# A change to a kernel

A Trainium2 kernel in Tile. Each change is traced through the code before it is run; then its result is given, and at the end why.

## The inputs

From the reference program:

~~~python
D_MODEL = 2048
BATCH = 1
SEQ = 512
DEPTH = 1
RMS_EPS = 1e-6
PLE_DIM = 256
SSD_HEAD_DIM = 64
SSD_INNER = D_MODEL
SSD_HEADS = SSD_INNER // SSD_HEAD_DIM
SSD_GROUPS = 4
SSD_STATE = 128
SSD_BC = SSD_GROUPS * SSD_STATE
SSD_CHUNK = 256
CONV_K = 4
CONV_CH = SSD_INNER + 2 * SSD_BC
POOL_WINDOWS = (2, 4, 8, 16)
POOL_WIDTH = D_MODEL
POOL_GROUPS = len(POOL_WINDOWS)
POOL_GROUP_W = POOL_WIDTH // POOL_GROUPS
ATTN_PATTERNS = ((128, 1), (512, 4), (2048, 16))
ATTN_HEAD_DIM = 128
ATTN_HEADS_PER_GROUP = 4
ATTN_HEADS = ATTN_HEADS_PER_GROUP * len(ATTN_PATTERNS)
ATTN_QKV_W = ATTN_HEADS * ATTN_HEAD_DIM
ATTN_OUT = ATTN_HEADS_PER_GROUP * ATTN_HEAD_DIM
ATTN_BLOCK = 128
N_BRANCHES = 3
IN_SIZES = (SSD_INNER, CONV_CH, SSD_HEADS,
            POOL_WIDTH, POOL_WIDTH,
            ATTN_QKV_W, ATTN_QKV_W, ATTN_QKV_W,
            ATTN_OUT,
            N_BRANCHES * D_MODEL)
N_IN = sum(IN_SIZES)
IN_SPLITS = tuple(int(s) for s in np.cumsum(IN_SIZES)[:-1])
~~~

The reference program's inputs, by name, type and shape:

~~~text
x: float32 [1, 512, 2048]
p: float32 [1, 1, 512, 256]
norm_g: float32 [1, 2048]
w_in: float32 [1, 2048, 20512]
conv_w: float32 [1, 4, 3072]
conv_b: float32 [1, 3072]
dt_bias: float32 [1, 32]
a_log: float32 [1, 32]
d_skip: float32 [1, 32]
ssd_norm_g: float32 [1, 2048]
w_br_ssd: float32 [1, 2048, 2048]
pool_w: float32 [1, 4, 512, 512]
pool_scale: float32 [1, 2048]
w_br_pool: float32 [1, 2048, 2048]
q_norm_g: float32 [1, 128]
k_norm_g: float32 [1, 128]
w_br_attn: float32 [1, 512, 2048]
w_out: float32 [1, 2048, 2048]
ple_norm_g: float32 [1, 2048]
w_ple_gate: float32 [1, 2048, 2048]
w_ple_proj: float32 [1, 256, 2048]
~~~

## The kernel

This version passes the check below. Parts that the changes do not touch are left out, as marked.

~~~python
from collections import deque
from contextlib import ExitStack
import concourse.bass as bass
import concourse.tile as tile
from concourse import mybir
from concourse.masks import make_identity
from concourse._compat import with_exitstack
F32 = mybir.dt.float32
F32R = mybir.dt.float32r
AF = mybir.ActivationFunctionType
ALU = mybir.AluOpType
AX = mybir.AxisListType
PSUM = bass.MemoryType.PSUM
DRAM = bass.MemoryType.DRAM
L = 512
D = 2048
NT = 52
EPS = 1e-6
NEG = -3e38
SCALE = 128.0 ** -0.5
Z_SSD, XBC, BM, CM, DT = 0, 2048, 4096, 4608, 5120
U_POOL, Z_POOL, QO, KO, VO, Z_ATT, GATES = 5152, 7200, 9248, 10784, 12320, 13856, 14368
# ... lines 23 to 25 left out
def hybrid_kernel(ctx: ExitStack, tc: tile.TileContext, x, p, norm_g, w_in, conv_w, conv_b, dt_bias, a_log,
# ... lines 27 to 29 left out
    V, A, G, PE = nc.vector, nc.scalar, nc.gpsimd, nc.tensor
    x, out = x[0], out[0]
    p, w_in, conv_w = p[0, 0], w_in[0], conv_w[0]
    w_br_ssd, pool_w, w_br_pool, w_br_attn = w_br_ssd[0], pool_w[0], w_br_pool[0], w_br_attn[0]
    w_out, w_ple_gate, w_ple_proj = w_out[0], w_ple_gate[0], w_ple_proj[0]
    const = ctx.enter_context(tc.tile_pool(name="const", bufs=1))
    big = ctx.enter_context(tc.tile_pool(name="big", bufs=2))
    wp = ctx.enter_context(tc.tile_pool(name="wp", bufs=3))
    psum = ctx.enter_context(tc.tile_pool(name="psum", bufs=3, space=PSUM))
    dram = ctx.enter_context(tc.tile_pool(name="dram", bufs=1, space=DRAM))
    held = {"stack": ctx.enter_context(ExitStack())}
    held["tp"] = held["stack"].enter_context(tc.tile_pool(name="tp", bufs=NT))
    def swap(name, as_=None):
        held["stack"].close()
        held["stack"] = ctx.enter_context(ExitStack())
        if name == "tp":
            held["tp"] = held["stack"].enter_context(tc.tile_pool(name="tq", bufs=NT))
        else:
            held["sp"] = held["stack"].enter_context(tc.tile_pool(name="sp", bufs=1))
    ctx.enter_context(tc.manual_schedule())
    def T(name="t", dtype=F32):
        return held["tp"].tile([128, L], dtype, name=name, tag="t")
    def PS():
        return psum.tile([128, L], F32, name="ps", tag="s", bufs=2)
    def PG():
# ... lines 55 to 61 stand in the diff
            try:
                next(q[0])
                return
            except StopIteration:
                q.popleft()
    def tick():
# ... lines 68 to 75 stand in the diff
            yield
    plan, raws, parts = [], {}, {}
    state = {"dma": 0, "split": 0}
    EARLY = 6
    def load(n):
        while state["dma"] <= n and state["dma"] < len(plan):
            if callable(plan[state["dma"]]):
                if "sp" not in held:
                    return
                plan[state["dma"]]("load")
            else:
                src, k, c = plan[state["dma"]]
                t = wp.tile([128, k, c], F32, name="raw", tag="raw", bufs=3)
                nc.sync.dma_start(out=t, in_=src.rearrange("(k p) c -> p k c", p=128))
                raws[state["dma"]] = t
            state["dma"] += 1
    def split(n):
        while state["split"] <= n and state["split"] < len(plan):
            i = state["split"]
            if callable(plan[i]) and "sp" not in held:
# ... lines 96 to 101 stand in the diff
                _, k, c = plan[i]
            if c == 32:
                hl = wp.tile([128, k, 2 * c], F32R, name="hi", tag="hi")
                A.copy(hl[:, :, 0:c], r)
                V.tensor_sub(hl[:, :, c:], r, hl[:, :, 0:c].bitcast(F32))
                parts[i] = hl
            else:
# ... lines 109 to 114 stand in the diff
                plan[i]("done")
            state["split"] += 1
            load(i + 3)
    jobs = []
    def product(ps, lh, ll, rh, rl, first, last):
        PE.matmul(ps, lhsT=lh, rhs=rh, start=first, stop=False)
        PE.matmul(ps, lhsT=lh, rhs=rl, start=False, stop=False)
        PE.matmul(ps, lhsT=ll, rhs=rh, start=False, stop=last)
    def job_a(w, c0, kn, xk, evac, pre=None, post=None):
        es = []
        for e in range(kn // 2):
            plan.append((w[e * 256:(e + 1) * 256, c0:c0 + L], 2, L))
            es.append(len(plan) - 1)
        def run():
            ps = {}
            for e, idx in enumerate(es):
                split(idx + (1 if idx < 4 else 2))
                hi, lo = parts.pop(idx)
                for t in range(4):
                    if e == 0:
                        ps[t] = PG()
                    for k in range(2):
                        kt = 2 * e + k
                        xh, xl = xk(kt, t)
                        product(ps[t], xh, xl, hi[:, k], lo[:, k], kt == 0, kt == kn - 1)
                if e == len(es) - 1:
                    for t in range(4):
                        evac(t, ps[t])
                    if post:
                        post()
                tick()
        jobs.append((pre, run))
    def job_b(w, c0, kn, xk, evac, pre=None, post=None, tiles=2):
        es = []
        for e in range(kn // 4):
            plan.append((w[e * 512:(e + 1) * 512, c0:c0 + tiles * 128], 4, tiles * 128))
            es.append(len(plan) - 1)
        def run():
            ps = {}
            for e, idx in enumerate(es):
                split(idx + 2)
                hi, lo = parts.pop(idx)
                for n in range(tiles):
                    if e == 0:
                        ps[n] = PG()
                    for k in range(4):
                        kt = 4 * e + k
                        xh, xl = xk(kt)
                        product(ps[n], hi[:, k, rows(n)], lo[:, k, rows(n)], xh, xl, kt == 0, kt == kn - 1)
                if e == len(es) - 1:
                    for n in range(tiles):
                        evac(n, ps[n])
                    if post:
                        post()
                tick()
        jobs.append((pre, run))
    def hook(f):
        jobs.append((f, lambda: None))
# ... lines 173 to 180 left out
    def make_left():
        sp = held["sp"]
        for n in ("S1", "S2", "S3", "S4"):
            SC[n] = tuple(sp.tile([128, 8, 256], F32R, name=n + "hl"[i], tag=n + "hl"[i]) for i in range(2))
        def part(i, name):
            return HT[i][:, 8 * (name[2] == "2") + q0:8 * (name[2] == "2") + q0 + 4,
                         256 * (name[1] == "2"):256 * (name[1] == "2") + 256].bitcast(F32)
        for q0 in (0, 4):
# ... lines 189 to 205 stand in the diff
            r = e * 256 + (1024 if n in "cd" else 0)
            c = c0 + (L if n in "bd" else 0)
            return w_in[r:r + 256, c:c + L].rearrange("(k p) c -> p k c", p=128)
        def fetch(n, e, small):
            if small:
                t = held["sp"].tile([128, 2, L], F32, name="rs", tag="rs", bufs=2)
            else:
                t = wp.tile([128, 2, L], F32, name="raw", tag="raw", bufs=3)
# ... lines 214 to 246 stand in the diff
        passes.append([(entry("a", e, (("a", False),)), entry("T2", e, (("b", True), ("d", False))),
                        entry("T3", e, ())) for e in range(4)])
# ... lines 249 to 277 stand in the diff
        def run():
            for es, names in zip(passes, lefts):
                for e in range(4):
                    for idx, name in zip(es[e], names):
                        split(idx + 2)
                        hi, lo = parts.pop(idx)
                        if e == 0:
                            ps[name] = ps.pop("L11") if name == "L12" else [PG(), PG()]
                        for t in range(2):
                            for k in range(2):
                                kt = 2 * e + k
                                xh, xl = left(name, kt, t)
                                first, last = e == 0 and k == 0 and name != "L12", e == 3 and k == 1
# ... lines 291 to 297 left out
    ident = const.tile([128, 128], F32, name="ident")
    make_identity(nc, ident)
    cols = const.tile([128, 188], F32, name="cols")
    SG, PSC, PLG, CB, QK, CW, DSK = 0, 16, 32, 48, 72, 76, 172
# ... lines 302 to 308 left out
    ss16, rt16 = sm(16), sm(16)
    ss16b, rt16b = sm(16), sm(16)
    scr16, scr16b = sm(16), sm(16)
    def rsqrt(dst, src, tmp, inv_n):
        V.tensor_scalar(src, src, inv_n, EPS, op0=ALU.mult, op1=ALU.add)
# ... lines 314 to 319 left out
    def split_to(hi, lo, src):
        A.copy(hi, src)
        V.tensor_sub(lo, src, hi.bitcast(F32))
    def split_scaled(hi, lo, ps, col):
        A.activation(hi, ps, AF.Identity, scale=col)
        V.scalar_tensor_tensor(lo, ps, col, hi.bitcast(F32), op0=ALU.mult, op1=ALU.subtract)
# ... lines 326 to 341 left out
    def load_columns():
        va, vb = T("va"), T("vb")
        V.memset(va[0:80, 0:128], 0.0)
        for o, ap, n in ((SG, ssd_norm_g, 16), (PSC, pool_scale, 16), (PLG, ple_norm_g, 16), (CB, conv_b, 24),
                         (QK, q_norm_g, 1), (QK + 1, k_norm_g, 1)):
            G.dma_start(out=va[o:o + n, 0:128], in_=ap[0].rearrange("(r c) -> r c", c=128))
        G.dma_start(out=vb[0:96, 0:128], in_=conv_w.rearrange("k (r c) -> (k r) c", c=128))
# ... lines 349 to 356 stand in the diff
        V.tensor_copy(cols[:, 0:76], ps[:, 0:76])
        V.tensor_copy(cols[:, CW:CW + 96], ps[:, 128:224])
        V.tensor_mul(cols[:, QK + 2:QK + 3], cols[:, QK:QK + 1], cols[:, QK + 1:QK + 2])
    def col(o):
        return cols[:, o:o + 1]
# ... lines 362 to 368 stand in the diff
            PE.matmul(ps[:, 0:128], lhsT=ident, rhs=ident, start=True, stop=True)
    def start():
        grow = T("grow")
        nc.sync.dma_start(out=grow[0:4], in_=norm_g.rearrange("o (r c) -> (o r) c", c=L))
        pt = load_p()
        load(0)
# ... lines 375 to 385 left out
        for kt in range(2):
            ps = PS()
            for t in range(4):
                c = (t % 2) * 256 + kt * 128
                PE.transpose(ps[:, rows(t)], pt[t // 2][:, c:c + 128], ident)
            pT[kt] = T("ph", F32R), T("pl", F32R)
            split_to(*pT[kt], ps)
        split(0)
        g_rows(0)
        g_rows(1)
        for j in range(2, 4):
# ... lines 397 to 402 stand in the diff
            A.activation(sq, xt[t][j], AF.Square, accum_out=ss16[:, 4 * t + j:4 * t + j + 1])
    def x_scale(t):
        V.tensor_reduce(rt16b[:, t:t + 1], ss16[:, 4 * t:4 * t + 4], axis=AX.X, op=ALU.add)
        rsqrt(rt16[:, t:t + 1], rt16b[:, t:t + 1], scr16[:, t:t + 1], 1.0 / D)
        for j in range(4):
            if j >= 2:
                G.tensor_scalar(xt[t][j], xt[t][j], rt16[:, t:t + 1], 1.0, op0=ALU.mult, op1=ALU.mult)
# ... lines 410 to 437 left out
    def hk(kt):
        return HT[0][:, kt], HT[1][:, kt]
    def hkt(kt, t):
        return HT[0][:, kt, rows(t)], HT[1][:, kt, rows(t)]
    def ple_evac(j):
        def f(t, ps):
            o = T("ple")
            if t % 4:
                V.tensor_copy(o, ps)
            else:
                A.copy(o, ps)
            nc.sync.dma_start(out=ple_d[rows(t), j * L:(j + 1) * L], in_=o)
        return f
    hook(start)
    hook(lambda: (x_sq(0), split(1), x_scale(0), x_sq(1)))
    hook(lambda: tasks.append(x_norm()))
# ... lines 454 to 478 stand in the diff
        m = T("mask")
        masks["t"] = m
        G.memset(m, 0.0)
        G.affine_select(out=m[:, 0:128], in_=m[:, 0:128], compare_op=ALU.is_ge, fill=NEG, base=0,
                        pattern=[[1, 128]], channel_multiplier=-1)
        G.affine_select(out=m[:, 128:256], in_=m[:, 128:256], compare_op=ALU.is_ge, fill=NEG, base=0,
                        pattern=[[-1, 128]], channel_multiplier=1)
        G.affine_select(out=m[:, 256:384], in_=m[:, 256:384], compare_op=ALU.is_ge, fill=NEG, base=0,
                        pattern=[[-1, 128]], channel_multiplier=1)
        v = m[:, 384:388]
        V.tensor_reduce(v, ident.rearrange("q (a c) -> q c a", c=4), axis=AX.X, op=ALU.max)
# ... lines 490 to 503 stand in the diff
            qv = raw[t].rearrange("q (h d) -> q h d", h=4)
            V.tensor_mul(qv, qv, rt[:, 4 * t:4 * t + 4][:, :, None].to_broadcast([128, 4, 128]))
        yield
        yield
        r = DIL[gi]
        for h in range(4):
            ps = PS()
# ... lines 511 to 517 left out
            if is_k:
                A.activation(ov, iv, AF.Identity, scale=col(QK + 2))
            else:
                A.copy(ov, iv)
# ... lines 522 to 529 stand in the diff
            oo[gi, h] = T("o")
        for b in range(4):
            wide = gi == 0 and b > 0
            kw = 256 if wide else 128
            nh = L // kw
            k0 = (b - 1) * 128 if wide else b * 128
# ... lines 536 to 543 left out
            for z in range(4 // nh):
# ... lines 545 to 550 left out
                ev = e.rearrange("q (h k) -> q h k", h=nh)
# ... lines 552 to 581 left out
            for h in range(4):
                if gi == 0:
                    ov, iv = oo[gi, h][:, rows(b)], ps[:, rows(h)]
                else:
                    ov, iv = oo[gi, h].rearrange("q (i r) -> q r i", r=4)[:, b], ps[:, rows(h)]
                if h % 2:
                    V.tensor_copy(ov, iv)
# ... lines 589 to 596 stand in the diff
    st_more = const.tile([128, 64], F32, name="st_more")
# ... lines 598 to 635 stand in the diff
        for gi in range(3):
            r = DIL[gi]
            for s in range(2):
                ps = PS()
                for b in range(4):
                    PE.transpose(ps[0:4, rows(b)], stat[gi][s][:, 4 * b:4 * b + 4], ident)
                o = T("st")
# ... lines 643 to 652 left out
        for gi in range(3):
# ... lines 654 to 658 left out
        V.tensor_add(z[0:4], z[0:4], rw[1, 1][0:4])
        V.tensor_add(z[0:4], z[0:4], rw[2, 1][0:4])
        for i in range(4):
            V.reciprocal(z[0:4, rows(i)], z[0:4, rows(i)])
            yield
        for gi in range(3):
            V.tensor_mul(rw[gi, 0][0:4], rw[gi, 0][0:4], z[0:4])
# ... lines 666 to 696 stand in the diff
    def dt_prep():
        d0 = T("dt0")
        dts["bias"], dts["a"] = d0[:, 0:32], d0[:, 32:64]
        dts["d0"] = d0
        for o, ap in ((0, dt_bias), (32, a_log)):
            nc.sync.dma_start(out=d0[:, o:o + 32], in_=row_bcast(ap, 32))
        A.activation(dts["a"], dts["a"], AF.Exp)
        c = T("tri")
        dts["c"] = c
        G.memset(c, 1.0)
# ... lines 707 to 718 stand in the diff
        dec, etot, t1, t2 = (d2[:, rows(i)] for i in range(4))
        t3, t4 = d0[:, rows(1)], d0[:, rows(2)]
        dts.update(dt=dt, acum=acum, ea=ea, dec=dec, etot=etot)
        yield
        yield
        ps = PS()
        for c in range(4):
            PE.transpose(ps[:, c * 64:c * 64 + 64], o[0:64, rows(c)], ident[0:64, 0:64])
        cv = lambda a: a.rearrange("q (c h) -> q c h", c=4)
        bc = lambda a: a[:, None, :].to_broadcast([128, 4, 32])
        pv = ps[:, 0:256].rearrange("q (c s h) -> q c s h", c=4, s=2)
        V.tensor_tensor(cv(t1), pv[:, :, 0], bc(dts["bias"]), op=ALU.add)
        V.tensor_tensor(cv(t1), pv[:, :, 1], cv(t1), op=ALU.add)
        V.scalar_tensor_tensor(t2, t1, -1.0, t1, op0=ALU.mult, op1=ALU.max)
        A.activation(t2, t2, AF.Exp, scale=-1.0)
        yield
        V.tensor_scalar(t3, t2, 2.0, None, op0=ALU.add)
# ... lines 736 to 743 left out
        V.scalar_tensor_tensor(t4, t4, 1.0, t2, op0=ALU.add, op1=ALU.mult)
        V.tensor_scalar(t1, t1, 0.0, None, op0=ALU.max)
        V.scalar_tensor_tensor(dt, t4, 2.0, t1, op0=ALU.mult, op1=ALU.add)
# ... lines 747 to 749 left out
        ps = PS()
# ... lines 751 to 759 left out
        ps = PS()
        PE.transpose(ps[:, 0:128], acum, ident)
        PE.transpose(ps[:, 128:256], ea, ident)
        V.tensor_copy(t1, ps[:, 0:128])
        V.tensor_copy(t2, ps[:, 128:256])
# ... lines 765 to 772 stand in the diff
            for c in range(4):
                PE.transpose(ps[:, rows(c)], bt[:, rows(c)], ident)
            btok[j] = T("btok")
            A.copy(btok[j], ps)
            ps = PS()
            for c in range(4):
                PE.matmul(ps[:, rows(c)], lhsT=bt[:, rows(c)], rhs=ct[:, rows(c)], start=True, stop=True)
            cbm[j] = T("cbm")
            V.tensor_mul(cbm[j].rearrange("q (c l) -> q c l", c=4), ps.rearrange("q (c l) -> q c l", c=4),
                         dts["tri"][:, None, :].to_broadcast([128, 4, 128]))
            yield
# ... lines 784 to 800 left out
    def ssd_core(j, t0):
# ... lines 802 to 805 left out
        st = {}
# ... lines 807 to 829 left out
        for c in range(4):
# ... lines 831 to 863 left out
            for k in range(4):
                o = conv[4 * j + k][:, rows(c)]
                V.scalar_tensor_tensor(o, o, col(DSK + 4 * j + k), y[:, rows(k)], op0=ALU.mult, op1=ALU.add)
# ... lines 867 to 981 stand in the diff
        def u_evac(i):
            def f(n, ps):
                u[2 * i + n] = T("u")
                A.copy(u[2 * i + n], ps)
# ... lines 986 to 1004 left out
        def zp_evac(i):
            def f(n, ps):
                zp[2 * i + n] = T("zp")
                A.activation(zp[2 * i + n], ps, AF.Silu)
            return f
        def lin_evac(i):
            def f(n, ps):
# ... lines 1012 to 1038 stand in the diff
                MT[n] = big.tile([128, 16, L], F32R, name="m" + n, tag="H")
        yield
        for k in range(4):
            kt = 4 * j + k
            ps = PS()
            for t in range(4):
                PE.transpose(ps[:, rows(t)], m[t, j][:, rows(k)], ident)
            A.copy(MT["h"][:, kt], ps)
# ... lines 1047 to 1053 stand in the diff
        for t in range(4):
            xn[t, j] = T("xn")
            nc.sync.dma_start(out=xn[t, j], in_=x[rows(t), j * L:(j + 1) * L])
    def wo_evac(j):
        def f(t, ps):
            V.tensor_add(xn[t, j], xn[t, j], ps)
            sq = T("sq")
            A.activation(sq, xn[t, j], AF.Square, accum_out=ss16[:, 4 * t + j:4 * t + j + 1])
# ... lines 1062 to 1076 left out
    for j in range(4):
        job_a(w_out, j * L, 16, lambda kt, t: (MT["h"][:, kt, rows(t)], MT["l"][:, kt, rows(t)]), wo_evac(j),
              pre=lambda j=j: load_x(j), post=lambda j=j: tasks.append(xn_task(j)))
# ... lines 1080 to 1084 left out
    def gate_evac(j):
        def f(t, ps):
            last = j == 3 and t in (1, 3)
            n = 2 if j == 3 and t == 3 else 1
            w = L // n
            s = T("sg") if last else ps
            eng = G if j == 3 and t == 1 else V
            for i in range(n):
                c = slice(i * w, (i + 1) * w)
                A.activation(s[:, c], ps[:, c], AF.Sigmoid, scale=rt16[:, t:t + 1])
                eng.tensor_tensor(ple[t][:, c], s[:, c], ple[t][:, c], op=ALU.mult)
                eng.tensor_tensor(xn[t, j][:, c], xn[t, j][:, c], ple[t][:, c], op=ALU.add)
                (nc.sync if j == 3 else G).dma_start(out=out[rows(t), j * L + i * w:j * L + (i + 1) * w], in_=xn[t, j][:, c])
        return f
    for j in range(4):
        job_a(w_ple_gate, j * L, 16, lambda kt, t: (Xh[kt][:, rows(t)], Xl[kt][:, rows(t)]), gate_evac(j),
              pre=(lambda j=j: load_ple(j)))
    for pre, run in jobs:
# ... lines 1103 to 1109 stand in the diff
_OUTS = [((1, 512, 2048), 'float32')]
def kernel(**inputs):
    import numpy as _np
    import concourse.bacc as _bacc
    import concourse.tile as _tile
    from concourse import mybir as _mybir
    from concourse.bass_utils import run_bass_kernel_spmd as _run
    nc = _bacc.Bacc("TRN2", target_bir_lowering=False, num_devices=1)
    arrays, args = {}, []
    for name in _INS:
        a = _np.ascontiguousarray(inputs[name])
        arrays[f"in_{name}_dram"] = a
        args.append(nc.dram_tensor(f"in_{name}_dram", a.shape, _mybir.dt.from_np(a.dtype), kind="ExternalInput").ap())
    for i, (shape, dtype) in enumerate(_OUTS):
        dt = _mybir.dt.from_np(_np.dtype(dtype))
        args.append(nc.dram_tensor(f"out_{i}_dram", shape, dt, kind="ExternalOutput").ap())
# ... lines 1126 to 1130 left out
~~~

## The check

Each version is built for the chip and then run in the instruction-level simulator with its race detector on. The run must end, and the outputs must be finite and agree with the reference within bounds. A version can fail by a data race, a semaphore race, a deadlock, NaN or inf, wrong values, a read of memory that it has not written, or a refusal by the build. The simulator fills memory that was never written with NaN and refuses most reads of bytes that still belong to an earlier tile. Tile gives a tile its slot at its first write; tiles of one tag take their slots in the order in which the code first writes them, while other ready work may be reordered; a deadlock over slots is found when the kernel is built. The race detector takes semaphore waits and drains, with what follows from them, as order. Queue order serves between TensorE's matmuls and transposes, except in the row-tile case below; on another engine it does not order a compute instruction's write after an earlier compute instruction's read, whatever the distance. It also counts as data races, when nothing orders them, two engines on one PSUM bank and 32-partition quadrant, reads included; two matmuls from different row tiles of one tiling mode into one bank and quadrant; and two Pool instructions in which different Q7 cores both read or both write the same 16 partitions, the cores being counted from each operand's start partition. A wait on an engine's compute instruction covers its earlier compute instructions. Most reads of SBUF or PSUM bytes last written under another tensor's name are refused, padding included.

## Change 1, to the kernel above

~~~diff
--- before.py
+++ after.py
@@ -55,7 +55,7 @@
         return psum.tile([128, L], F32, name="pg", tag="g", bufs=6)
     def rows(t):
         return slice(t * 128, (t + 1) * 128)
-    tasks, other = deque(), deque()
+    tasks, other, third = deque(), deque(), deque()
     now = {"t": 0}
     def step(q):
         while q:
@@ -68,8 +68,12 @@
         now["t"] += 1
         step(tasks)
         step(other)
+        step(third)
     def flush():
-        while tasks or other:
+        while tasks:
+            tick()
+    def flush_all():
+        while tasks or other or third:
             tick()
     def fresh(t0, n):
         while now["t"] < t0 + n:
@@ -96,6 +100,7 @@
                 return
             load(i)
             if callable(plan[i]):
+                plan[i]("mix")
                 r, k, c = plan[i]("raw"), 2, L
             else:
                 r = raws.pop(i)
@@ -109,6 +114,8 @@
                 hi = wp.tile([128, k, c], F32R, name="hi", tag="hi")
                 lo = wp.tile([128, k, c], F32R, name="lo", tag="lo")
                 A.copy(hi, r)
+                if state["dma"] > i + 1 and callable(plan[i + 1]):
+                    plan[i + 1]("mix")
                 (G if 1 < i < EARLY else V).tensor_tensor(lo, r, hi.bitcast(F32), op=ALU.subtract)
                 parts[i] = (hi, lo)
             if callable(plan[i]):
@@ -189,17 +196,22 @@
             x = {}
             for n in ("L11", "L21", "L22", "L12"):
                 x[n] = sp.tile([128, 4, 256], F32, name="x4", tag="t2", bufs=4)
-                (G if n == "L12" else V).tensor_tensor(x[n], part(0, n), part(1, n), op=ALU.add)
+                V.tensor_tensor(x[n], part(0, n), part(1, n), op=ALU.add)
+                if n in ("L21", "L12"):
+                    yield
             x["S3"] = sp.tile([128, 4, 256], F32, name="x4", tag="rs", bufs=2)
             V.tensor_sub(x["S3"], x["L11"], x["L21"])
             V.tensor_add(x["L22"], x["L21"], x["L22"])
+            yield
             V.tensor_sub(x["L11"], x["L22"], x["L11"])
             V.tensor_sub(x["L12"], x["L12"], x["L11"])
+            yield
             for n, o in (("S2", "L11"), ("S3", "S3"), ("S4", "L12"), ("S1", "L22")):
                 h, l = (SC[n][i][:, q0:q0 + 4] for i in range(2))
                 A.copy(h, x[o])
                 V.tensor_sub(l, x[o], h.bitcast(F32))
-            yield
+                if n in ("S3", "S1"):
+                    yield
     def s_block(c0, evac):
         raw, ps, st = {}, {}, {}
         def src(n, e):
@@ -214,33 +226,28 @@
             nc.sync.dma_start(out=t, in_=src(n, e))
             raw[n, e] = t
         def entry(name, e, loads):
+            mixed = []
             def f(what):
                 if what == "load":
                     for n, small in loads:
                         fetch(n, e, small)
-                elif what == "raw":
+                elif what == "mix":
+                    if mixed:
+                        return
+                    mixed.append(1)
                     if name == "T2":
                         V.tensor_sub(raw["b", e], raw["d", e], raw["b", e])
                         t = held["sp"].tile([128, 2, L], F32, name="t2", tag="t2", bufs=4)
                         V.tensor_add(t, raw["b", e], raw["a", e])
-                        raw["T2", e], raw["T3", e] = t, raw.pop(("b", e))
-                        raw.pop(("a", e)), raw.pop(("d", e))
+                        raw["T2", e] = t
                     elif name == "T1":
-                        V.tensor_sub(raw["d", e], raw["d", e], raw["T2", e])
-                        return raw["d", e]
+                        t = held["sp"].tile([128, 2, L], F32, name="t1", tag="rs", bufs=2)
+                        V.tensor_sub(t, raw["d", e], raw["T2", e])
+                        raw["T1", e] = t
                     elif name == "T4":
                         V.tensor_sub(raw["T2", e], raw["T2", e], raw["c", e])
-                        return raw["T2", e]
-                    return raw[name, e]
-                elif name in ("T3", "T1", "T4", "c"):
-                    raw.pop(({"T1": "d", "T4": "T2"}.get(name, name), e))
-                    if name == "T4":
-                        raw.pop(("c", e), None)
-            if name == "c":
-                keep = f
-                def f(what):
-                    if what != "done":
-                        return keep(what)
+                elif what == "raw":
+                    return raw[{"T3": "b", "T4": "T2"}.get(name, name), e]
             plan.append(f)
             return len(plan) - 1
         passes = []
@@ -249,29 +256,27 @@
         passes.append([(entry("d", e, (("d", False),)), entry("T1", e, ())) for e in range(4)])
         passes.append([(entry("c", e, (("c", False),)), entry("T4", e, ())) for e in range(4)])
         lefts = (("L11", "S2", "S3"), ("S4", "S1"), ("L12", "L22"))
-        def tile_():
-            return held["sp"].tile([128, L], F32, name="st", tag="st", bufs=8)
         def after(name):
             for t in range(2):
                 p = ps[name][t]
                 if name == "L11":
-                    st["u2", t] = tile_()
+                    st["u2", t] = st_tile()
                     A.copy(st["u2", t], p)
                 elif name == "S2":
                     V.tensor_add(st["u2", t], st["u2", t], p)
                 elif name == "S3":
-                    st["u3", t] = tile_()
+                    st["u3", t] = st_tile()
                     V.tensor_add(st["u3", t], st["u2", t], p)
                 elif name == "S4":
                     V.tensor_add(st["u2", t], st["u2", t], p)
                 elif name == "S1":
-                    o = tile_()
+                    o = st_tile()
                     V.tensor_add(st["u2", t], st["u2", t], p)
                     V.tensor_add(o, st["u3", t], p)
                     evac(t, 1, st["u2", t], st["u2", t])
                     evac(2 + t, 1, o, o)
                 elif name == "L12":
-                    evac(t, 0, p, tile_())
+                    evac(t, 0, p, st_tile())
                 elif name == "L22":
                     V.tensor_sub(st["u3", t], st["u3", t], p)
                     evac(2 + t, 0, st["u3", t], st["u3", t])
@@ -349,8 +354,8 @@
         for i in range(2):
             G.dma_start(out=cols[64 * i:64 * i + 64, DSK:DSK + 16],
                         in_=bass.AP(tensor=d_skip.tensor, offset=d_skip.offset + i, ap=[[0, 64], [2, 16]]))
-        yield
-        yield
+        return va, vb
+    def turn_columns(va, vb):
         ps = PS()
         PE.transpose(ps[:, 0:76], va[0:76, 0:128], ident[0:76, 0:76])
         PE.transpose(ps[:, 128:224], vb[0:96, 0:128], ident[0:96, 0:96])
@@ -362,7 +367,7 @@
     Hh = big.tile([128, 16, L], F32R, name="hh", tag="H")
     Hl = big.tile([128, 16, L], F32R, name="hl", tag="H")
     HT = [Hh, Hl]
-    gb = []
+    gb, vab = [], []
     def warm(n):
         ps = PG()
         for _ in range(n):
@@ -397,6 +402,7 @@
             gb.append(T("gb"))
             G.dma_start(out=gb[j], in_=row_bcast(norm_g, L, j * L))
         load_xt(3)
+        vab.append(load_columns())
     def x_sq(t):
         for j in range(4):
             sq = T("sq")
@@ -454,25 +460,69 @@
     for j in range(4):
         job_a(w_ple_proj, j * L, 2, lambda kt, t: (pT[kt][0][:, rows(t)], pT[kt][1][:, rows(t)]), ple_evac(j))
     hook(flush)
+    hook(lambda: turn_columns(*vab.pop()))
     gate_d = dram.tile([3, L, D], F32, name="gate_d")
+    qkv_d = dram.tile([L, GATES - QO], F32, name="qkv_d")
+    bc_d = dram.tile([8, 128, L], F32, name="bc_d")
+    dt_d = dram.tile([64, L], F32, name="dt_d")
+    def st_tile():
+        return held["sp"].tile([128, L], F32, name="st", tag="st", bufs=8)
     def gate_evac(br, j):
         def f(t, half, src, o):
             A.activation(o, src, AF.Sigmoid)
             c = (j + half) * L
             nc.scalar.dma_start(out=gate_d[br, rows(t), c:c + L], in_=o)
         return f
+    def qkv_evac(c0):
+        def f(t, half, src, o):
+            if src is not o:
+                A.copy(o, src)
+            c = c0 - QO + half * L
+            nc.scalar.dma_start(out=qkv_d[rows(t), c:c + L], in_=o)
+        return f
     def enter():
         swap("sp")
-        load(state["split"])
-        split(state["split"])
         tasks.append(make_left())
-        step(tasks)
     hook(enter)
-    for br in (0, 2, 1):
+    dt_job_entry = len(plan)
+    plan.append((w_in[:, DT:DT + 32], 16, 32))
+    def dt_run():
+        split(dt_job_entry + 2)
+        hl = parts.pop(dt_job_entry)
+        ps = PG()
+        for kt in range(16):
+            xh, xl = hk(kt)
+            PE.matmul(ps[0:64], lhsT=hl[:, kt], rhs=xh, start=kt == 0, stop=False)
+            PE.matmul(ps[0:64], lhsT=hl[:, kt], rhs=xl, start=False, stop=kt == 15)
+        o = st_tile()
+        A.copy(o[0:64], ps[0:64])
+        nc.scalar.dma_start(out=dt_d[:, :], in_=o[0:64])
+        tick()
+    jobs.append((None, dt_run))
+    conv = {}
+    def conv_evac(ct0, get):
+        def f(n, ps):
+            ct = ct0 + n
+            a = get()
+            A.activation(a, ps, AF.Identity, bias=col(CB + ct), scale=col(CW + 72 + ct))
+            for s in range(1, 4):
+                V.scalar_tensor_tensor(a[:, s:], ps[:, :L - s], col(CW + (3 - s) * 24 + ct), a[:, s:],
+                                       op0=ALU.mult, op1=ALU.add)
+            A.activation(a, a, AF.Silu)
+            if ct >= 16:
+                nc.scalar.dma_start(out=bc_d[ct - 16], in_=a)
+            else:
+                conv[ct] = a
+        return f
+    for ct in range(16, 24, 2):
+        job_b(w_in, XBC + ct * 128, 16, hk, conv_evac(ct, st_tile))
+    hook(flush)
+    for b in range(5):
+        s_block(QO + 1024 * b, qkv_evac(QO + 1024 * b))
+    for br in (2, 0, 1):
         for j in (0, 2):
             s_block(GATES + br * D + j * L, gate_evac(br, j))
     hook(lambda: swap("tp"))
-    hook(lambda: tasks.append(load_columns()))
     qT, kT, vv, oo, stat = {}, {}, {}, {}, {}
     masks = {}
     def make_masks():
@@ -490,14 +540,48 @@
         V.tensor_scalar(v, v, -NEG, NEG, op0=ALU.mult, op1=ALU.add)
         mv = m[:, 256:384].rearrange("q (a c) -> q a c", c=4)
         V.tensor_tensor(mv, mv, v[:, None, :].to_broadcast([128, 32, 4]), op=ALU.min)
-    def qk_evac(raw, ss):
-        def f(t, ps):
-            q, sq = T("q"), T("sq")
-            A.copy(q, ps)
-            G.tensor_tensor(sq, q, q, op=ALU.mult)
+    def qkv_src(name, gi, t):
+        c = {"q": QO, "k": KO, "v": VO, "z": Z_ATT}[name] - QO + gi * L
+        if name == "v" and gi > 0:
+            return qkv_d.rearrange("(i r) c -> r i c", r=4)[t, :, c:c + L]
+        return qkv_d[rows(t), c:c + L]
+    def fetch_qkv(name, gi):
+        r = {}
+        for t in range(4):
+            r[t] = T(name)
+            nc.sync.dma_start(out=r[t], in_=qkv_src(name, gi, t))
+        return r
+    def qk_prep(name, gi, dst):
+        ss, rt, tmp = (ss16, rt16, scr16) if name == "q" else (ss16b, rt16b, scr16b)
+        raw = fetch_qkv(name, gi)
+        yield
+        yield
+        for t in range(4):
+            sq = T("sq")
+            G.tensor_tensor(sq, raw[t], raw[t], op=ALU.mult)
             V.tensor_reduce(ss[:, 4 * t:4 * t + 4], sq.rearrange("q (h d) -> q h d", h=4), axis=AX.X, op=ALU.add)
-            raw[t] = q
-        return f
+            if t % 2:
+                yield
+        yield from qk_norm(gi, raw, ss, rt, tmp, dst, name == "k")
+    at = {"begun": -1, "done": -1}
+    def prep_all():
+        for gi in range(3):
+            while at["begun"] < gi - 1:
+                yield
+            yield from qk_prep("q", gi, qT)
+            while at["done"] < gi - 1:
+                yield
+            yield from qk_prep("k", gi, kT)
+            at[gi] = True
+        yield from dt_task()
+        yield from ssd_prep()
+    def attn_all():
+        for gi in range(3):
+            while gi not in at:
+                yield
+            at["begun"] = gi
+            yield from attn_core(gi)
+            at["done"] = gi
     def qk_norm(gi, raw, ss, rt, tmp, dst, is_k):
         rsqrt(rt, ss, tmp, 1.0 / 128)
         for t in range(4):
@@ -522,8 +606,11 @@
             dst[gi, h] = o
             if h % 2 == 1:
                 yield
-    def attn_core(gi, t0):
-        yield from fresh(t0, 2)
+    def attn_core(gi):
+        for t, v in fetch_qkv("v", gi).items():
+            vv[gi, t] = v
+        yield
+        yield
         nm, den = stat[gi]
         r = DIL[gi]
         for h in range(4):
@@ -589,8 +676,9 @@
                 else:
                     A.copy(ov, iv)
             yield
-        if gi == 2:
-            other.append(combine())
+        for h in range(4):
+            G.dma_start(out=oo_d[gi, h], in_=oo[gi, h])
+    oo_d = dram.tile([3, 4, 128, L], F32, name="oo_d")
     sm_mx = sm(4)
     for gi in range(3):
         stat[gi] = (sm(16), sm(16)) if gi == 0 else None
@@ -598,38 +686,6 @@
     stat[1] = (st_more[:, 0:16], st_more[:, 16:32])
     stat[2] = (st_more[:, 32:48], st_more[:, 48:64])
     hook(make_masks)
-    def v_perm(gi):
-        def f(kt, t):
-            if gi == 0:
-                return hkt(kt, t)
-            return tuple(HT[i][:, kt].rearrange("q (i r) -> q r i", r=4)[:, t] for i in range(2))
-        return f
-    def v_evac(gi):
-        def f(t, ps):
-            v = T("v")
-            if t % 2:
-                V.tensor_copy(v, ps)
-            else:
-                A.copy(v, ps)
-            vv[gi, t] = v
-        return f
-    def attention(gi):
-        rq, rk = {}, {}
-        job_a(w_in, QO + gi * L, 16, hkt, qk_evac(rq, ss16),
-              post=lambda: tasks.append(qk_norm(gi, rq, ss16, rt16, scr16, qT, False)))
-        job_a(w_in, KO + gi * L, 16, hkt, qk_evac(rk, ss16b),
-              post=lambda: tasks.append(qk_norm(gi, rk, ss16b, rt16b, scr16b, kT, True)))
-        job_a(w_in, VO + gi * L, 16, v_perm(gi), v_evac(gi), post=lambda: tasks.append(attn_core(gi, now["t"])))
-    for gi in range(3):
-        attention(gi)
-    za_d = dram.tile([4, 128, L], F32, name="za_d")
-    ya_d = dram.tile([4, 128, L], F32, name="ya_d")
-    def za_evac(j):
-        def f(n, ps):
-            z = T("za")
-            A.activation(z, ps, AF.Silu)
-            nc.scalar.dma_start(out=za_d[2 * j + n], in_=z)
-        return f
     w_d = dram.tile([12, L], F32, name="w_d")
     def combine():
         rw = {}
@@ -666,31 +722,29 @@
             G.dma_start(out=w_d[4 * gi:4 * gi + 4, :], in_=rw[gi, 0][0:4])
         yield
         yield
+        za = fetch_qkv("z", 0)
         for h in range(4):
             for gi in range(3):
-                wb = T("wb")
+                wb, o = T("wb"), T("o")
                 nc.sync.dma_start(out=wb, in_=row_bcast(w_d, L, (4 * gi + h) * L))
-                rw[gi, h, "b"] = wb
+                nc.sync.dma_start(out=o, in_=oo_d[gi, h])
+                rw[gi, h, "b"], oo[gi, h] = wb, o
             yield
             for gi in range(3):
                 (V if gi == 0 else G).tensor_tensor(oo[gi, h], oo[gi, h], rw[gi, h, "b"], op=ALU.mult)
+            ps, z = PS(), T("za")
+            for t in range(4):
+                PE.transpose(ps[:, rows(t)], za[t][:, rows(h)], ident)
+            A.activation(z, ps, AF.Silu)
             yield
             o = oo[0, h]
             V.tensor_add(o, o, oo[1, h])
             V.tensor_add(o, o, oo[2, h])
-            G.dma_start(out=ya_d[h], in_=o)
-    conv = {}
-    def conv_evac(ct0):
-        def f(n, ps):
-            ct = ct0 + n
-            a = T("cv")
-            A.activation(a, ps, AF.Identity, bias=col(CB + ct), scale=col(CW + 72 + ct))
-            for s in range(1, 4):
-                V.scalar_tensor_tensor(a[:, s:], ps[:, :L - s], col(CW + (3 - s) * 24 + ct), a[:, s:],
-                                       op0=ALU.mult, op1=ALU.add)
-            A.activation(a, a, AF.Silu)
-            conv[ct] = a
-        return f
+            V.tensor_mul(o, o, z)
+            a, b = T("yah", F32R), T("yal", F32R)
+            split_to(a, b, o)
+            Yah[h] = (a, b)
+    Yah = {}
     dts = {}
     acT_d = dram.tile([128, 128], F32, name="acT_d")
     eaT_d = dram.tile([128, 128], F32, name="eaT_d")
@@ -707,12 +761,10 @@
         G.affine_select(out=c[:, 0:128], in_=c[:, 0:128], compare_op=ALU.is_ge, fill=0.0, base=0,
                         pattern=[[1, 128]], channel_multiplier=-1)
         dts["tri"], dts["one"] = c[:, 0:128], c[:, 128:256]
-    hook(dt_prep)
-    def dt_evac(ps):
+    def dt_task():
+        dt_prep()
         o = T("dtf")
-        A.copy(o[0:64], ps[0:64])
-        other.append(dt_task(o))
-    def dt_task(o):
+        nc.sync.dma_start(out=o[0:64], in_=dt_d[:, :])
         d1, d2 = T("dt1"), T("dt2")
         d0 = dts["d0"]
         dt, da, acum, ea = (d1[:, rows(i)] for i in range(4))
@@ -765,8 +817,13 @@
         G.dma_start(out=acT_d[:, :], in_=t1)
         G.dma_start(out=eaT_d[:, :], in_=t2)
     btok, cbm = {}, {}
-    def ssd_prep(t0):
-        yield from fresh(t0, 2)
+    def ssd_prep():
+        for j in range(4):
+            for i in (16 + j, 20 + j):
+                conv[i] = T("cv")
+                nc.sync.dma_start(out=conv[i], in_=bc_d[i - 16])
+        yield
+        yield
         for j in range(4):
             bt, ct = conv[16 + j], conv[20 + j]
             ps = PS()
@@ -867,115 +924,13 @@
             ssd_done[j] = c
             yield
     ssd_done = {}
-    dt_job_entry = len(plan)
-    plan.append((w_in[:, DT:DT + 32], 16, 32))
-    def dt_run():
-        split(dt_job_entry + 2)
-        hl = parts.pop(dt_job_entry)
-        ps = PG()
-        for kt in range(16):
-            xh, xl = hk(kt)
-            PE.matmul(ps[0:64], lhsT=hl[:, kt], rhs=xh, start=kt == 0, stop=False)
-            PE.matmul(ps[0:64], lhsT=hl[:, kt], rhs=xl, start=False, stop=kt == 15)
-        dt_evac(ps)
-        tick()
-    jobs.append((None, dt_run))
-    for ct in range(16, 24, 2):
-        job_b(w_in, XBC + ct * 128, 16, hk, conv_evac(ct),
-              post=(lambda: tasks.append(ssd_prep(now["t"]))) if ct == 22 else None)
-    for j in range(4):
-        for i in range(2):
-            ct = 4 * j + 2 * i
-            job_b(w_in, XBC + ct * 128, 16, hk, conv_evac(ct),
-                  post=(lambda j=j: tasks.append(ssd_core(j, now["t"]))) if i else None)
-    Y, Yh, Yl, sq_sum = conv, {}, {}, {}
-    def z_evac(kt0):
-        def f(n, ps):
-            kt = kt0 + n
-            assert ssd_done[kt // 4] == 3
-            z = T("zs")
-            A.activation(z, ps, AF.Silu)
-            y = Y[kt]
-            V.tensor_mul(y, y, z)
-            A.activation(z, y, AF.Square)
-            if kt == 0:
-                sq_sum["t"] = z
-            else:
-                G.tensor_tensor(sq_sum["t"], sq_sum["t"], z, op=ALU.add)
-        return f
-    for kt in range(0, 16, 2):
-        job_b(w_in, Z_SSD + kt * 128, 16, hk, z_evac(kt))
-    def y_norm():
-        yield
-        s, r, v = sq_sum["t"], T("r"), T("v")
-        ps = PS()
-        PE.matmul(ps, lhsT=dts["one"], rhs=s, start=True, stop=True)
-        V.tensor_scalar(v, ps, 1.0 / D, EPS, op0=ALU.mult, op1=ALU.add)
-        A.activation(s, v, AF.Sqrt)
-        for i in range(4):
-            V.reciprocal(r[:, rows(i)], s[:, rows(i)])
-        V.tensor_mul(s, r, r)
-        V.tensor_mul(s, s, v)
-        V.tensor_scalar(s, s, -0.5, 1.5, op0=ALU.mult, op1=ALU.add)
-        V.tensor_mul(r, r, s)
-        yield
-        for k0 in range(0, 16, 3):
-            ks = range(k0, min(k0 + 3, 16))
-            for kt in ks:
-                V.scalar_tensor_tensor(Y[kt], Y[kt], col(SG + kt), r, op0=ALU.mult, op1=ALU.mult)
-            for kt in ks:
-                Yh[kt], Yl[kt] = T("yh", F32R), T("yl", F32R)
-                A.copy(Yh[kt], Y[kt])
-                (V if kt % 3 == 0 else G).tensor_tensor(Yl[kt], Y[kt], Yh[kt].bitcast(F32), op=ALU.subtract)
-            yield
-    hook(lambda: tasks.append(y_norm()))
-    for j in range(2):
-        job_b(w_in, Z_ATT + j * 256, 16, hk, za_evac(j))
-    m, gs, MT = {}, {}, {}
-    def load_gates(br, j):
-        for t in range(4):
-            gs[t, j] = T("g")
-            nc.sync.dma_start(out=gs[t, j], in_=gate_d[br, rows(t), j * L:(j + 1) * L])
-    def merge(br, w, kn, xk, first, pre=None, after=None):
-        def ev(j):
-            def f(t, ps):
-                g = gs.pop((t, j))
-                V.tensor_mul(g, g, ps)
-                if first:
-                    m[t, j] = g
-                else:
-                    G.tensor_tensor(m[t, j], m[t, j], g, op=ALU.add)
-            return f
-        for j in range(4):
-            job_a(w, j * L, kn, lambda kt, t: tuple(a[:, rows(t)] for a in xk(kt)), ev(j),
-                  pre=lambda j=j: (pre() if pre and j == 0 else None, load_gates(br, j)),
-                  post=(lambda j=j: after(j)) if after else None)
-    merge(0, w_br_ssd, 16, lambda kt: (Yh[kt], Yl[kt]), True, pre=flush)
-    Yah = {}
-    def ya_split():
-        for h in range(4):
-            y, z = T("ya"), T("za")
-            nc.sync.dma_start(out=y, in_=ya_d[h])
-            nc.sync.dma_start(out=z, in_=za_d[h])
-            Yah[h] = (y, z)
-        yield
-        yield
-        for h in range(4):
-            y, z = Yah[h]
-            V.tensor_mul(y, y, z)
-            a, b = T("yah", F32R), T("yal", F32R)
-            split_to(a, b, y)
-            Yah[h] = (a, b)
-            yield
-    def merge_att():
-        merge(2, w_br_attn, 4, lambda kt: Yah[kt], False, pre=flush)
-    hook(lambda: tasks.append(ya_split()))
     inv = const.tile([128, 16], F32, name="inv")
     def make_inv():
         for t in range(16):
             G.memset(inv[:, t:t + 1], 1.0 / (t + 1))
     hook(make_inv)
-    Yp, Yph = {}, {}
+    Yph = {}
+    yp_d = dram.tile([16, 128, L], F32, name="yp_d")
     def pool_group(g):
         w = WINDOWS[g]
         u, zp, pl = {}, {}, {}
@@ -1012,27 +967,110 @@
                 k = 2 * i + n
                 kt = 4 * g + k
                 V.scalar_tensor_tensor(zp[k], ps, col(PSC + kt), zp[k], op0=ALU.mult, op1=ALU.mult)
-                Yp[kt] = zp[k]
+                G.dma_start(out=yp_d[kt], in_=zp[k])
             return f
         for i in range(2):
             job_b(w_in, U_POOL + g * L + i * 256, 16, hk, u_evac(i),
                   post=(lambda: tasks.append(pooled())) if i else None)
-        if g == 0:
-            merge_att()
         for i in range(2):
             job_b(w_in, Z_POOL + g * L + i * 256, 16, hk, zp_evac(i))
         for i in range(2):
             job_b(pool_w[g], i * 256, 4, lambda kt: pl[kt], lin_evac(i), pre=flush)
+    hook(lambda: (third.append(prep_all()), other.append(attn_all())))
     for g in range(4):
         pool_group(g)
-    def yp_split():
+    hook(flush_all)
+    for j in range(4):
+        for i in range(2):
+            ct = 4 * j + 2 * i
+            job_b(w_in, XBC + ct * 128, 16, hk, conv_evac(ct, lambda: T("cv")),
+                  post=(lambda j=j: tasks.append(ssd_core(j, now["t"]))) if i else None)
+    Y, Yh, Yl, sq_sum = conv, {}, {}, {}
+    def z_evac(kt0):
+        def f(n, ps):
+            kt = kt0 + n
+            assert ssd_done[kt // 4] == 3
+            z = T("zs")
+            A.activation(z, ps, AF.Silu)
+            y = Y[kt]
+            V.tensor_mul(y, y, z)
+            A.activation(z, y, AF.Square)
+            if kt == 0:
+                sq_sum["t"] = z
+            else:
+                G.tensor_tensor(sq_sum["t"], sq_sum["t"], z, op=ALU.add)
+        return f
+    hook(lambda: other.append(combine()))
+    for kt in range(0, 16, 2):
+        job_b(w_in, Z_SSD + kt * 128, 16, hk, z_evac(kt))
+    def y_norm():
+        yield
+        s, r, v = sq_sum["t"], T("r"), T("v")
+        ps = PS()
+        PE.matmul(ps, lhsT=dts["one"], rhs=s, start=True, stop=True)
+        V.tensor_scalar(v, ps, 1.0 / D, EPS, op0=ALU.mult, op1=ALU.add)
+        A.activation(s, v, AF.Sqrt)
+        for i in range(4):
+            V.reciprocal(r[:, rows(i)], s[:, rows(i)])
+        V.tensor_mul(s, r, r)
+        V.tensor_mul(s, s, v)
+        V.tensor_scalar(s, s, -0.5, 1.5, op0=ALU.mult, op1=ALU.add)
+        V.tensor_mul(r, r, s)
+        yield
         for kt in range(16):
-            a, b = T("yph", F32R), T("ypl", F32R)
-            split_to(a, b, Yp[kt])
-            Yph[kt] = (a, b)
-            if kt % 3 == 2:
+            V.scalar_tensor_tensor(Y[kt], Y[kt], col(SG + kt), r, op0=ALU.mult, op1=ALU.mult)
+            if kt % 4 == 3:
                 yield
-    hook(lambda: tasks.append(yp_split()))
+        for k0 in range(0, 16, 2):
+            while k0 >= 8 and not at.get("merge0"):
+                yield
+            for kt in (k0, k0 + 1):
+                Yh[kt], Yl[kt] = T("yh", F32R), T("yl", F32R)
+                A.copy(Yh[kt], Y[kt])
+                V.tensor_tensor(Yl[kt], Y[kt], Yh[kt].bitcast(F32), op=ALU.subtract)
+            yield
+    m, gs, MT = {}, {}, {}
+    m_d = dram.tile([L, L], F32, name="m_d")
+    def load_gates(br, j, ts=range(4)):
+        for t in ts:
+            if j == 3 and (t, 3) not in m and br != 2:
+                m[t, 3] = T("m")
+                nc.sync.dma_start(out=m[t, 3], in_=m_d[rows(t), :])
+            gs[t, j] = T("g")
+            nc.sync.dma_start(out=gs[t, j], in_=gate_d[br, rows(t), j * L:(j + 1) * L])
+    def merge(br, w, kn, xk, first, last=None, after=None):
+        def ev(j):
+            def f(t, ps):
+                g = gs.pop((t, j))
+                V.tensor_mul(g, g, ps)
+                if first and j == 3:
+                    G.dma_start(out=m_d[rows(t), :], in_=g)
+                elif first:
+                    m[t, j] = g
+                else:
+                    G.tensor_tensor(m[t, j], m[t, j], g, op=ALU.add)
+            return f
+        for j in range(4):
+            job_a(w, j * L, kn, lambda kt, t: tuple(a[:, rows(t)] for a in xk(kt)), ev(j),
+                  pre=lambda j=j: (last() if last and j == 3 else None, load_gates(br, j, range(3 if (br, j) == (1, 0) else 4))),
+                  post=(lambda j=j: after(j)) if after else None)
+    def yp_stream():
+        yp = {}
+        for kt in range(0, 18, 2):
+            yield
+            for k in (kt - 2, kt - 1):
+                if k >= 0:
+                    Yph[k] = T("yph", F32R), T("ypl", F32R)
+                    split_to(*Yph[k], yp[k])
+            for k in (kt, kt + 1):
+                if k < 16:
+                    yp[k] = T("yp")
+                    nc.sync.dma_start(out=yp[k], in_=yp_d[k])
+        load_gates(1, 0, [3])
+    hook(lambda: other.append(y_norm()))
+    merge(2, w_br_attn, 4, lambda kt: Yah[kt], True)
+    hook(lambda: (at.update(merge0=True), step(other)))
+    merge(0, w_br_ssd, 16, lambda kt: (Yh[kt], Yl[kt]), False, last=lambda: other.append(yp_stream()))
     def m_turn(j):
         if j == 0:
             for i, n in enumerate("hl"):
@@ -1047,7 +1085,7 @@
             V.tensor_sub(MT["l"][:, kt], ps, MT["h"][:, kt].bitcast(F32))
             if k % 2:
                 yield
-    merge(1, w_br_pool, 16, lambda kt: Yph[kt], False, pre=flush, after=lambda j: tasks.append(m_turn(j)))
+    merge(1, w_br_pool, 16, lambda kt: Yph[kt], False, after=lambda j: tasks.append(m_turn(j)))
     hook(lambda: [step(tasks) for _ in range(2)])
     xn, Xh, Xl = {}, {}, {}
     def load_x(j):
@@ -1103,7 +1141,7 @@
         if pre:
             pre()
         run()
-    flush()
+    flush_all()
 _INS = ['x', 'p', 'norm_g', 'w_in', 'conv_w', 'conv_b', 'dt_bias', 'a_log', 'd_skip', 'ssd_norm_g', 'w_br_ssd',
         'pool_w', 'pool_scale', 'w_br_pool', 'q_norm_g', 'k_norm_g', 'w_br_attn', 'w_out', 'ple_norm_g',
         'w_ple_gate', 'w_ple_proj']
~~~

### Trace

1. Hunks in diff order.
 - Queues: `third` is added, `flush` drains only `tasks`, and `flush_all` drains all three.
 - `split`: calls `plan[i]("mix")`, and mixes entry i+1 after `A.copy(hi, r)`.
 - `make_left`: more yields, and V replaces G.
 - `entry`: T1 becomes a new tile of tag `rs`; `tile_` becomes `st_tile`.
 - Columns: loading moves into `start`, the transposes into `turn_columns`.
 - New DRAM: `qkv_d`, `bc_d`, `dt_d`, `oo_d`, `yp_d`, `m_d`. The dt and B/C jobs move before the s_blocks, and five s_blocks now produce q, k, v, z.
 - Attention runs as `prep_all` (third) and `attn_all` (other) beside the pool groups.
 - `combine` multiplies by silu(z) and fills `Yah`.
 - Merge order becomes 2, 0, 1, with `m_d` spilling column 3 and `yp_stream` reloading pool results.

2. `mix` order. Could T2 be mixed before its loads exist? Split of i ends with `load(i + 3)`, and the call is guarded by `state["dma"] > i + 1`, so the fetch of i+1 was issued. T2_e reads `a`, `b`, `d`. It writes `b` and a new tile and leaves `a` alone, so the `lo` subtraction of `a`, emitted after it, still reads good bytes. T1 now writes its own tile, so `d` survives its own `lo`. T4 overwrites T2 only in pass 3, after T1 and T2's split. The keys resolve: T3 gives `b`, T4 gives `T2`, T1 gives `T1`. `mixed` prevents a second subtraction. Closed.

3. Slots of `rs` (2). b_e is loaded after the split of T2_{e-1}, while b_{e-1} lives until T3_{e-1}: two live. T1_0 is allocated in the split of d_0 (entry 12), after T3_3 (entry 11), and lives until entry 13; T1_1 comes at 14. One live. The next block's b_0 (entry 29) loads at split 26, after T1_3 at 19. Tag `t2` (4): the next T2_0 is written at split 28, after T4_3 at 27. Tag `raw` (3): at most two within a block, as a_e and d_e in pass 1, and three on entry to the first from the last B/C job. No excess.

4. Does `make_left` finish before the s_blocks need it? It has 6 yields per q0, 12 in all. Ticks: 1 for dt, 16 for the four B/C jobs. T2_0 is mixed in the last job at e=2, after 1+12+2 = 15 ticks, by which time all 13 steps are nearly two ticks past. `hook(flush)` also covers it. Its second `rs` tile is emitted before b_0's load, reached after 13 ticks. Closed.

5. sp space: S tiles 8×8 KiB = 64, t2 16, rs 8, st 16, total 104 KiB; tp is 52×2 = 104 KiB. Unchanged. `st`: u2, u3, o and the L12 tile, two each, make 8, and u3 lives longest. PSUM: `g` has L11, S2, S3 at two each, 6 of 6, and the B/C jobs evacuate before them.

6. Columns: `conv_evac` reads `col(CB + ct)` in the B/C jobs. `turn_columns` is hooked before `enter`, so `cols` is written first, and `va`/`vb` are read before `swap` closes their pool. The transposes read `va[0:76]` and `vb[0:96]`, inside the memset and DMA rows.

7. Coverage of `qkv_d`: width GATES−QO = 5120, and five blocks of 1024 fill it. Within a block half 0 and half 1 are each evacuated for t and 2+t, so every row is written. V for gi>0 reads `"(i r) c -> r i c"`[t], the same permutation as the removed `v_perm`. z is at 4608 to 5120. `dt_d` is written on 64 rows and read on 64. `bc_d` has 8 planes, ct 16 to 23. Writer and reader DMAs share a DRAM tile, so a completion wait is generated; the Trainium skill's DMA page says the queue alone would not order them, and no line relies on it.

8. Do the cooperating generators stall? `prep_all` gi=0 passes both tests with −1. gi=1 q needs begun ≥ 0; k needs done ≥ 0. `attn_all` waits for key gi in `at`, set after k. Each tick steps both, so there is no circular wait, and `flush_all` ends.

9. tq slots during the pool phase. Attention: qT, kT, vv, oo at 4 each, a mask, next q raw and qT 8, a few temporaries: about 30. Pool: `pl` pairs 8, zp or u 4, scratch: about 14. Near the end, dt tiles 5 and B/C 8 with btok and cbm join while next-q tiles are gone. The estimate lies below 52, but the inner lines of `attn_core` and `pooled` are left out, so it cannot be made exact.

10. Does `combine` finish before `Yah[kt]` is read? It is queued before eight z jobs of 4 ticks: 32. Its printed yields are 4 + 2 + 8 = 14, plus hidden ones for six stat rows and the maxima. A total over 32 looks unlikely; those lines are left out. In the head loop, transposes of `za[t][:, rows(h)]` give channel by token, matching `oo`. `oo` is reloaded from `oo_d`, written at the end of `attn_core`.

11. `y_norm` against merge(0). merge(2) gives 4×2 = 8 ticks and the hook one more: 9 steps. Steps 1–2 build r, 3–6 scale Y, 7–9 split kt 0–5. merge(0) e=0 uses 0, 1; its tick splits 6, 7; the next gives 8, 9, then 10–11, 12–13, 14–15 after e=4. e=7 needs 14, 15. Closed.

12. tq slots in the merges. Before merge(0) j=3: m 12, Yh/Yl 32. Its pre adds m[t,3] 4 and gates 4: exactly 52. `yp_stream` first allocates after e=1, when kt 0–3 (8 tiles) have had their last read: 46. Later steps release 4 and add 4. After 8 ticks: m 16, Yph 24, yp 2, and merge(1) takes gates 3: 45. The next step gives 49. The last step, k=15: 16+3+30+1+2 = 52, then yp goes and gate 3 takes the last slot: 52. j=1: 16+32+4 = 52. Never 53, and each wait is for an access emitted earlier. `ev` for (1,0) needs gate 3 only at e=7; it is loaded at the tick of e=1.

13. `m_d`: branch 2, j=3 stores all four t. Branch 0 reloads because `(t, 3) not in m`; branch 1 finds it present. Branches 2, 0, 1 each add once, and gate planes match `br`. Values hold.

14. `hi` tag with the moved dt entry at index 4: `dt_run` splits through 6, so three live tiles (4, 5, 6) in 3 buffers; `lo` has two. The next conv job's split of 7 follows the pop and matmuls of 4. Entry 5 is subtracted on G, SBUF only, legal.

15. Weighing: no fault is certain. The riskiest change is the 52-slot fit of `yp_stream` and the late gate load, closed by `range(3 if (br, j) == (1, 0) else 4)` and `load_gates(1, 0, [3])`. What remains is the slot count where attention and pool overlap, which would show as a deadlock at build. The forecast is a pass.

Verdict before the run: it passes the check (chance of passing: 77 in 100).

### Result

The version passed the check. It also gave the right result on a Trainium2 chip.

## Why change 1 passed

A near version deadlocked:

~~~text
DeadlockException: Deadlock detected!
Tile yl_14479 (needed by I-14481, InstTensorTensor from kernel.py::1025) is waiting for a slot of tag 't' of pool 'tq' (bufs=52); all of that tag's slots are held by cv_12297, cv_12303, g_13957, g_13959, g_13961, g_13963, g_14047, g_14049, g_14051, g_14053, g_14143, g_14145, g_14147, g_14149, g_14229, g_14231, g_14233, g_14235, g_14315, g_14317, g_14319, g_14321, r_14033, yh_14090, yh_14095, yh_14134, yh_14139, yh_14186, yh_14191, yh_14306, yh_14311, yh_14358, yh_14363, yh_14398, yh_14403, yh_14438, yh_14443, yh_14478, yl_14091, yl_14096, yl_14135, yl_14140, yl_14187, yl_14192, yl_14307, yl_14 [cut]
[cut]
~~~

From that version to this one (the hunks that bear on the fault; one other is left out):

~~~diff
--- before.py
+++ after.py
@@ -1016,9 +1018,12 @@
         V.tensor_mul(r, r, s)
         yield
+        for kt in range(16):
+            V.scalar_tensor_tensor(Y[kt], Y[kt], col(SG + kt), r, op0=ALU.mult, op1=ALU.mult)
+            if kt % 4 == 3:
+                yield
         for k0 in range(0, 16, 2):
-            while k0 >= 6 and not at.get("merge0"):
+            while k0 >= 8 and not at.get("merge0"):
                 yield
             for kt in (k0, k0 + 1):
-                V.scalar_tensor_tensor(Y[kt], Y[kt], col(SG + kt), r, op0=ALU.mult, op1=ALU.mult)
                 Yh[kt], Yl[kt] = T("yh", F32R), T("yl", F32R)
                 A.copy(Yh[kt], Y[kt])
@@ -1026,6 +1031,10 @@
             yield
     m, gs, MT = {}, {}, {}
-    def load_gates(br, j):
-        for t in range(4):
+    m_d = dram.tile([L, L], F32, name="m_d")
+    def load_gates(br, j, ts=range(4)):
+        for t in ts:
+            if j == 3 and (t, 3) not in m and br != 2:
+                m[t, 3] = T("m")
+                nc.sync.dma_start(out=m[t, 3], in_=m_d[rows(t), :])
             gs[t, j] = T("g")
             nc.sync.dma_start(out=gs[t, j], in_=gate_d[br, rows(t), j * L:(j + 1) * L])
@@ -1035,5 +1044,7 @@
                 g = gs.pop((t, j))
                 V.tensor_mul(g, g, ps)
-                if first:
+                if first and j == 3:
+                    G.dma_start(out=m_d[rows(t), :], in_=g)
+                elif first:
                     m[t, j] = g
                 else:
@@ -1042,20 +1053,19 @@
         for j in range(4):
             job_a(w, j * L, kn, lambda kt, t: tuple(a[:, rows(t)] for a in xk(kt)), ev(j),
-                  pre=lambda j=j: (last() if last and j == 3 else None, load_gates(br, j)),
+                  pre=lambda j=j: (last() if last and j == 3 else None, load_gates(br, j, range(3 if (br, j) == (1, 0) else 4))),
                   post=(lambda j=j: after(j)) if after else None)
     def yp_stream():
-        lo = {}
+        yp = {}
         for kt in range(0, 18, 2):
             yield
             for k in (kt - 2, kt - 1):
                 if k >= 0:
-                    a = T("yph", F32R)
-                    A.copy(a, lo[k].bitcast(F32))
-                    V.tensor_sub(lo[k], lo[k].bitcast(F32), a.bitcast(F32))
-                    Yph[k] = (a, lo[k])
+                    Yph[k] = T("yph", F32R), T("ypl", F32R)
+                    split_to(*Yph[k], yp[k])
             for k in (kt, kt + 1):
                 if k < 16:
-                    lo[k] = T("ypl", F32R)
-                    nc.sync.dma_start(out=lo[k].bitcast(F32), in_=yp_d[k])
+                    yp[k] = T("yp")
+                    nc.sync.dma_start(out=yp[k], in_=yp_d[k])
+        load_gates(1, 0, [3])
     hook(lambda: other.append(y_norm()))
     merge(2, w_br_attn, 4, lambda kt: Yah[kt], True)
~~~

The near version broke on tag `t` of pool `tq`, 52 slots, while `y_norm` splits Y during `merge(0)`, j=0.

In the near version the message lists 20 `g` tiles, 2 `cv`, 1 `r` and 15 `yh`. That leaves 14 of the 52 for `yl`, whose list is cut. By the code, the `g` are likely 16 merge sums plus 4 gates, and the `cv` are Y[14] and Y[15]. `yl_14479`, likely `Yl[14]`, is the 53rd. The gates free only at the evacuation after e=7, which needs that very tile, so the wait is circular.

Two changes cut the count. `G.dma_start(out=m_d[rows(t), :], in_=g)` sends column 3 of the sum to DRAM, leaving 12. The separate scaling loop reads `r` for the last time before any split. The same moment then holds 12+4+2+15+14 = 47, and the last split peaks at 12+4+1+32 = 49.

Column 3 returns only before j=3, when Y is gone: 12+32+4+4 = 52. `yp_stream` allocates after reads have freed Yh/Yl, and `range(3 if (br, j) == (1, 0) else 4)` holds back one gate, keeping its end at 52. The deciding rule, from the task's text and the message, is that a slot frees only after its tile's accesses, and the build refuses a cycle.

The trace in hindsight. The forecast was right. Step 12 decided it: its sums of 52, 46, 45, 49 and 52 recount correctly, and step 13 closes the `m_d` spill. But the trace never sums the moment where the near version broke, the splits of kt 6 to 15 in `merge(0)`, j=0. Step 11 checks only their timing there; the missing peak is 49. Step 15 therefore names the later `yp_stream` fit as the riskiest and the overlap of attention and pool as what remains, but not this moment. Steps 9 and 10 rest on left-out lines and estimates ("about 30", "looks unlikely"); the pass settles both for this build, namely the attention and pool overlap and `Yah` being ready in time.

To carry over. When a Tile change reorders merges or streams tiles through one shared tag, sum the live tiles at every allocating step, including inside background generators, and check that no waiting tile is needed by the work that would free the slots.
